# A change to a kernel

A Trainium2 kernel in raw Bass. Each change is traced through the code before it is run; then its result is given, and at the end why.

## The inputs

From the reference program:

~~~python
D_MODEL = 1024
BATCH = 1
SEQ = 256
DEPTH = 1
DEC_BATCH = 8
DEC_SEQ = 8
PAST_LEN = 2048
PAGE_SIZE = 128
DN_HEADS = 8
DN_DK = 128
DN_DV = 128
DN_CONV = 4
DN_CHUNK = 64
GM_WIDTH = 1024
GM_GROUPS = 8
GM_CHUNK = 128
N_EXPERTS = 32
TOP_K = 4
D_EXPERT = 1024
SWIGLU_LIMIT = 7.0
SWIGLU_ALPHA = 1.702
MOE_BLOCK = 128
PLE_DIM = 256
EPS = 1e-6
QK_W = DN_HEADS * DN_DK
V_W = DN_HEADS * DN_DV
QKV_W = 2 * QK_W + V_W
IN_SIZES = (QKV_W, DN_HEADS, DN_HEADS, V_W, GM_WIDTH, GM_WIDTH, D_MODEL, D_MODEL)
IN_COLS = sum(IN_SIZES)
kernel_name = 'hybrid_gdn_chunkmlp_moe_step'
~~~

The reference program's inputs, by name, type and shape:

~~~text
x_prompt: float32 [1, 256, 1024]
x_sample: float32 [8, 8, 1024]
state_delta: float32 [1, 8, 8, 128, 128]
state_conv: float32 [1, 8, 3, 3072]
p_prompt: float32 [1, 1, 256, 256]
p_sample: float32 [1, 8, 8, 256]
norm1_g: float32 [1, 1024]
w_in: float32 [1, 1024, 8208]
conv_w: float32 [1, 4, 3072]
a_log: float32 [1, 8]
dt_bias: float32 [1, 8]
dn_norm_g: float32 [1, 128]
w_proj_a: float32 [1, 1024, 1024]
gm_ln_g: float32 [1, 1024]
gm_ln_b: float32 [1, 1024]
gm_ws: float32 [1, 8, 128, 128]
gm_bs: float32 [1, 8, 128]
w_proj_b: float32 [1, 1024, 1024]
w_out: float32 [1, 1024, 1024]
norm2_g: float32 [1, 1024]
router_w: float32 [1, 1024, 32]
router_b: float32 [1, 32]
moe_w1: float32 [1, 32, 1024, 2048]
moe_b1: float32 [1, 32, 2048]
moe_w2: float32 [1, 32, 1024, 1024]
moe_b2: float32 [1, 32, 1024]
norm3_g: float32 [1, 1024]
ple_w: float32 [1, 256, 1024]
ple_gate_w: float32 [1, 1024, 1024]
final_norm_g: float32 [1024]
~~~

## The kernel

This version passes the check below. Parts that the changes do not touch are left out, as marked.

~~~python
from contextlib import ExitStack
import numpy as np
import concourse.bass as bass
from concourse import mybir
F32 = mybir.dt.float32
BF16 = mybir.dt.bfloat16
I32 = mybir.dt.int32
U32 = mybir.dt.uint32
ALU = mybir.AluOpType
ACT = mybir.ActivationFunctionType
AX = mybir.AxisListType
P = 128
D = 1024
KD = D // P
SEQ, DB, DS = 256, 8, 8
TOK = SEQ + DB * DS
TILES = ((0, 128), (128, 128), (256, 64))
H = 8
QKV = 3 * D
FT = QKV // P
TAPS = 4
G = 8
NE, TOPK = 32, 4
SLOTS = 64
MAXB = NE + TOK * TOPK // SLOTS
PLE = 256
EPS = 1e-6
LIMIT, ALPHA = 7.0, 1.702
COL_AB, COL_GATE, COL_U, COL_V, COL_MA, COL_MB = 3072, 3088, 4112, 5136, 6160, 7184
LEVELS = (7, 7, 3)
FAR = 16384.0
CONST = {}
def _constants():
    i = np.arange(P)
    row, col = i[:, None], i[None, :]
    same8 = (row // DS == col // DS)
    parts = [("ident", row == col), ("ones", np.ones((P, P))),
             ("tri", col >= row), ("tri8", (col >= row) & same8), ("same8", same8),
             ("before", row < col)]
    for lev in range(7):
        n = 1 << lev
        parts.append((f"level{lev}", (row // (2 * n) == col // (2 * n)) & ((row // n) % 2 == 0) & ((col // n) % 2 == 1)))
    parts += [("seq8", row // DS == i[None, :DB]),
              ("slot", np.broadcast_to(i[None, :] % SLOTS, (P, P))),
              ("block", np.broadcast_to(i[None, :SLOTS], (P, SLOTS))),
              ("expert", np.broadcast_to(i[None, :NE], (P, NE))),
# ... lines 47 to 49 left out
    at, out = 0, []
# ... lines 51 to 55 left out
CONSTS = _constants()
NCONST = CONSTS.shape[1]
def hybrid_layer(nc, t):
    ctx = ExitStack()
    with ctx:
        sems = {}
        def sem(name):
            if name not in sems:
                sems[name] = ctx.enter_context(nc.semaphore(name))
            return sems[name]
        arena_words = 53000
        arena = ctx.enter_context(nc.sbuf_tensor("arena", [P, arena_words], F32))
        top = [0]
        def region(words):
            at = top[0]
            top[0] += words
            assert top[0] <= arena_words, top[0]
            return at
        def view(at, *dims):
            n = int(np.prod(dims))
            v = arena[:, at:at + n]
            if len(dims) == 1:
                return v
            names = "abcd"[:len(dims)]
            return v.rearrange(f"p ({' '.join(names)}) -> p {' '.join(names)}",
                               **{k: d for k, d in zip(names, dims)})
        UNIT = 4096
        slot_at = [region(UNIT) for _ in range(6)]
        FRONT_SLOTS = 2
# ... lines 85 to 94 left out
        def cst(name, rows=P, cols=None):
            at, n = CONST[name]
            return arena[0:rows, cst_at + at:cst_at + at + (n if cols is None else cols)]
        ident = cst("ident")
# ... lines 99 to 101 left out
        qkvT = view(qkv_at, FT, TOK)
        gateT = view(gate_at, KD, TOK)
        uT = view(u_at, KD, TOK)
        vtok = view(slot_at[2], 3, D)
        oT = view(qkv_at, H, TOK)
        maT = view(slot_at[2] + 3 * D, H, TOK)
        mbT = view(slot_at[2] + 3 * D + H * TOK, H, TOK)
        rs = view(slot_at[2], 2 * H, TOK)
        ZW = 3 + SEQ + DB * (3 + DS)
        CW = ZW - 3
# ... lines 112 to 121 left out
        def heads(at):
            return view(at, H, P)
        DBm, AT, mT, X, XT, W, rT, r = [heads(scratch + i * 1024) for i in range(8)]
        Al = [DBm, r]
        qd, kd, qS = [heads(x_at + i * 1024) for i in range(3)]
        GR, S, S0x = [heads(big_at + i * 1024) for i in range(3)]
        S0 = [view(v_at + i * 1024, DB, P) for i in range(3)] + [view(big_at + 2048, DB, P)]
        sgm = view(scratch, KD, TOK)
# ... lines 130 to 132 left out
        WT = view(scratch + 5120, G, P)
        WT8 = view(scratch + 6144, G, 64)
# ... lines 135 to 139 left out
        sm = [small_at]
        def small(*dims):
            n = int(np.prod(dims))
            v = view(sm[0], *dims) if len(dims) > 1 else arena[:, sm[0]:sm[0] + n]
            sm[0] += n
            assert sm[0] <= small_at + 1100
            return v
# ... lines 147 to 156 left out
        gce = small(3, 16)
        dcol = small(3, 8)
        gend = small(3, 8)
        tA = small(3, 8)
        tB = small(3, 8)
        msum = small(3)
        mvar = small(3)
        mrs = small(3)
        g_conv = colsT[:, 0:FT * TAPS].rearrange("p (t f) -> p t f", f=FT)
        g1, g2, g3 = (colsT[:, 96 + 8 * i:104 + 8 * i] for i in range(3))
        dng = colsT[:, 120:121]
        mo = [hT_at]
        uslot3 = 5
        def moe(*dims):
            n = int(np.prod(dims))
            v = view(mo[0], *dims) if len(dims) > 1 else arena[:, mo[0]:mo[0] + n]
            mo[0] += n
            assert mo[0] <= small_at
            return v
# ... lines 176 to 216 left out
        ps = ctx.enter_context(nc.psum_tensor("ps", [P, 8, 512], F32))
        pj = [ps[:, 0, :], ps[:, 1, :]]
        def pair(b, n=P):
            return ps[:, b:b + 2, :].rearrange("p a (h c) -> p (a h) c", c=P)[:, :, 0:n]
        G01, G23, G45 = (lambda n=P: pair(2, n)), (lambda n=P: pair(4, n)), (lambda n=P: pair(6, n))
# ... lines 222 to 228 left out
        NCH = len(chunk_src)
        C_GATE, C_U, C_V, C_MA, C_MB, C_PA, C_PB, C_WO = 6, 8, 10, 12, 14, 16, 18, 20
        landed = [sem(f"weights_landed{s}") for s in range(6)]
        used = [sem(f"weights_used{s}") for s in range(6)]
        N_QKV, N_AB, N_GATE, N_U, N_V, N_MA, N_MB, N_YA, N_YB, N_WO, N_END = (
            0, 24, 25, 33, 41, 47, 55, 63, 71, 79, 85)
        free_at = [4 * (c + 1) for c in range(6)]
        for n0, per in ((N_GATE, 4), (N_U, 4), (N_V, 3), (N_MA, 4), (N_MB, 4), (N_YA, 4), (N_YB, 4), (N_WO, 3)):
# ... lines 237 to 239 left out
        def bank_wait(pe, n):
            if n >= 2:
                pe.wait_ge(bank_free[n % 2], n // 2)
        def evacuated(eng, n):
            eng.wait_ge(bank_free[n % 2], n // 2 + 1)
        def chunk_wait(eng, c):
            eng.wait_ge(landed[c % FRONT_SLOTS], 16 * (c // FRONT_SLOTS + 1))
        before = [len([c for c in range(NCH) if c % FRONT_SLOTS == s]) for s in range(6)]
        uslot = [(u + 2) % 6 for u in range(6)]
        class Chain:
            def __init__(self, eng, s):
                self.eng, self.s, self.n = eng, s, 0
            def __call__(self, ins):
                self.n += 1
                ins.then_inc(self.s, 1)
            def wait(self):
                self.eng.wait_ge(self.s, self.n)
            def link(self, ins):
                self(ins)
                self.wait()
# ... lines 260 to 277 left out
            def chunk(c):
                sp.wait_ge(proj_done, free_at[c - FRONT_SLOTS])
                sp.dma_start(slots[c % FRONT_SLOTS], chunk_src[c]).then_inc(landed[c % FRONT_SLOTS], 16)
# ... lines 281 to 285 left out
                sp.wait_ge(sem("S0_new"), h + 1)
                sp.dma_start(t["out_sd_s"][0, :, h].rearrange("b k v -> k b v"), S0[h % 4]).then_inc(sem(f"S0_stored{h % 4}"), 16)
            chunk(C_PA + 1)
            sp.wait_ge(sem("o_normed"), 3)
# ... lines 290 to 311 left out
            def unit_src(e, u):
                if u < 4:
                    return t["moe_w1"][0, e, u * 256:(u + 1) * 256, :].rearrange("(k p) n -> p k n", p=P)
                return t["moe_w2"][0, e, (u - 4) * 512:(u - 3) * 512, :].rearrange("(k p) n -> p k n", p=P)
            def unit_dst(u):
                return slots[uslot[u]].rearrange("p k n -> p (k n)").rearrange("p (k n) -> p k n", k=2 if u < 4 else 4)
# ... lines 318 to 359 left out
            def fill_old(n):
                if n >= 3:
                    pool.wait_ge(sem("conv_done"), n - 2)
                    pool.wait_ge(sem("last3_done"), 2 * (n - 2))
                pool.wait_ge(sem("old_turned"), n // 4 + 1)
                zs = zpad[n % 3][:, 3 + SEQ:].rearrange("p (b j) -> p b j", b=DB)
                pool.tensor_copy(zs[:, :, 0:3], oldT[:, n, :].rearrange("p (b j) -> p b j", b=DB)).then_inc(sem("old_filled"), 1)
            def keep_last(n):
                evacuated(pool, n)
                zs = zpad[n % 3][:, 3 + SEQ:].rearrange("p (b j) -> p b j", b=DB)
                pool.tensor_copy(last3[:, n, 0:3], zpad[n % 3][:, SEQ:SEQ + 3]).then_inc(sem("last3_done"), 1)
                pool.tensor_copy(last3[:, n, 3:27].rearrange("p (b j) -> p b j", b=DB), zs[:, :, DS:DS + 3]).then_inc(sem("last3_done"), 1)
# ... lines 372 to 382 left out
            def load_state(i):
                pool.dma_start(S0[i % 4], t["state_delta"][0, :, i % H].rearrange("b k v -> k b v")).then_inc(sem(f"S0_in{i % 4}"), 16)
# ... lines 385 to 395 left out
                    pool.wait_ge(sem("kS_done"), 1)
# ... lines 397 to 411 left out
                pool.wait_ge(sem("kS_head"), i - 3)
# ... lines 413 to 417 left out
                pool.wait_ge(sem("u_ready"), 3)
# ... lines 419 to 423 left out
            pool.wait_ge(sem("o_normed"), 3)
# ... lines 425 to 440 left out
        def _(pe):
            def mm(out, lhsT, rhs, first, last):
                return pe.matmul(out, lhsT, rhs, start=first, stop=last, skip_group_check=True)
# ... lines 444 to 459 left out
            def features(n, c, m, rhs):
                chunk_wait(pe, c)
                bank_wait(pe, n)
                for k in range(KD):
                    last = mm(pj[n % 2][:, 0:TOK], slots[c % FRONT_SLOTS][:, k, m * P:(m + 1) * P], rhs[:, k, :], k == 0, k == KD - 1)
                last.then_inc(proj_done, 1)
            def rows(n, c, tt, lhs):
                t0, tn = TILES[tt]
                chunk_wait(pe, c)
                bank_wait(pe, n)
                for k in range(KD):
                    last = mm(pj[n % 2][0:tn, :], lhs[:, k, t0:t0 + tn], slots[c % FRONT_SLOTS][:, k, :], k == 0, k == KD - 1)
                last.then_inc(proj_done, 1)
# ... lines 473 to 496 left out
            def fill(count=1):
                for _ in range(count):
                    n = filled[0]
                    filled[0] += 1
                    if n < N_V:
                        features(n, C_GATE + (n - N_GATE) // 4, (n - N_GATE) % 4, hT)
                    elif n < N_MA:
                        rows(n, C_V + (n - N_V) // 3, (n - N_V) % 3, hT)
                    else:
                        features(n, C_MA + (n - N_MA) // 4, (n - N_MA) % 4, hT)
# ... lines 507 to 515 left out
            for tt, (t0, tn) in enumerate(TILES):
# ... lines 517 to 568 left out
                if tt == 1:
                    for h in range(H):
                        mm(G01(tn)[:, h, :], S[:, h, :], qkvT[:, H + h, t0:t0 + tn], True, True)
                        m = mm(G23(tn)[:, h, :], S[:, h, :], qd[:, h, 0:tn], True, True)
                    m.then_inc(sem("kS_done"), 1)
                if tt == 2:
                    for h in range(H):
                        pe.wait_ge(sem(f"S0_in{h % 4}"), 16 * (h // 4 + 1))
                        for b in range(DB):
                            c0 = t0 + DS * b
                            mm(G01()[:, h, DS * b:DS * b + DS], S0[h % 4][:, b, :], qkvT[:, H + h, c0:c0 + DS], True, True)
                            m = mm(G23()[:, h, DS * b:DS * b + DS], S0[h % 4][:, b, :], qd[:, h, DS * b:DS * b + DS], True, True)
                        m.then_inc(sem("kS_head"), 1)
                pe.wait_ge(sem("rT_ready"), tt + 1)
                for h in range(H):
                    m = pe.transpose(G45()[0:tn, h, :], rT[:, h, 0:tn], ident)
                m.then_inc(sem("r_done"), 1)
                pe.wait_ge(sem("r_ready"), tt + 1)
                pe.wait_ge(sem("X_ready"), L0 + LEVELS[tt])
                for h in range(H):
                    m = mm(G01()[0:tn, h, :], XT[0:tn, h, 0:tn], r[0:tn, h, :], True, True)
                m.then_inc(sem("u_done"), 1)
                pe.wait_ge(sem("u_ready"), tt + 1)
                if tt:
                    pe.wait_ge(sem("qS_ready"), tt)
                for h in range(H):
                    m = mm(G23(tn)[:, h, :], W[0:tn, h, :], mT[0:tn, h, 0:tn], True, True)
                m.then_inc(sem("o_done"), 1)
                if tt < 2:
                    for h in range(H):
# ... lines 599 to 605 left out
            for h in range(H):
                pe.wait_ge(sem("uexp_ready"), h + 1)
                if h >= 2:
                    pe.wait_ge(sem("S0_new"), h - 1)
                elif h == 1:
                    pe.wait_ge(sem("o_ready"), 3)
                for a in range(2):
                    mm(ps[:, [6, 4][h % 2] + a, :], kd[0:64, h, :], [X, XT][h % 2][0:64, 4 * a:4 * a + 4, :], True, True).then_inc(sem("S0_product"), 1)
                if h % 2:
                    fill()
            assert filled[0] == N_YA
            pe.wait_ge(sem("mlp_in"), 16 * 12)
            for g in range(G):
                pe.transpose(G01()[:, g, :], wnat[:, g, :], ident)
            for g in range(G):
                m = pe.transpose(G23(64)[0:64, g, :], wnat8[0:64, g, :], ident[0:64, 0:64])
            m.then_inc(sem("wT_done"), 1)
            pe.wait_ge(sem("gated_ready"), 1)
            for i in range(8):
                features(N_YA + i, C_PA + i // 4, i % 4, oT)
            pe.wait_ge(sem("vnorm_ready"), 3)
            pe.wait_ge(sem("WT_ready"), 2)
            for tt, (t0, tn) in enumerate(TILES):
                for a in range(2):
                    for g in range(4 * a, 4 * a + 4):
                        wt = WT[:, g, :] if tt < 2 else WT8[0:64, g, :]
                        m = mm(ps[:, 2 + 2 * tt + a, P * (g % 4):P * (g % 4) + tn], vtok[0:tn, tt, g * P:(g + 1) * P], wt, True, True)
                    m.then_inc(sem("mix_done"), 1)
            pe.wait_ge(sem("us_ready"), 6)
            for i in range(8):
                features(N_YB + i, C_PB + i // 4, i % 4, uT)
            pe.wait_ge(sem("merged"), KD)
# ... lines 638 to 661 left out
            pe.wait_ge(sem("blocks_ready"), 1)
            mm(ps[0:NE, 4, 8:9], cst("tri", NE, NE), cnt[0:NE, 4:5], True, True).then_inc(sem("through_done"), 1)
            pe.wait_ge(sem("rank_ready"), 3)
            for tt, (t0, tn) in enumerate(TILES):
# ... lines 666 to 675 left out
            def select(value):
                pe.wait_ge(sem("psel_ready"), value)
                for tt, (t0, tn) in enumerate(TILES):
                    for g in range(2):
                        m = mm(ps[64 * g:64 * g + 64, 3, :], Psel[0:tn, tt, :], h2[0:tn, tt, 512 * g:512 * g + 512], tt == 0, tt == 2)
                m.then_inc(sem("sel_done"), 1)
            def turn_rows(value):
                pe.wait_ge(sem("xsel_ready"), value)
                for j in range(4):
                    m = pe.transpose(ps[:, 5, P * j:P * j + P], xsel[:, P * j:P * j + P], ident)
                m.then_inc(sem("xT_done"), 1)
            def combine(tt, y_value, free_value):
                t0, tn = TILES[tt]
                if tt == 0:
                    pe.wait_ge(sem("ysb_ready"), y_value)
                    pe.wait_ge(sem("pgT_ready"), y_value)
                pe.wait_ge(sem("comb_free"), free_value)
                for g in range(2):
                    m = mm(ps[:, 6 + g, :], PgT[64 * g:64 * g + 64, t0:t0 + P], y_sb[64 * g:64 * g + 64, :], True, True)
                m.then_inc(sem("comb_done"), 1)
# ... lines 696 to 779 left out
        def _(act):
            ch = Chain(act, sem("act_chain"))
            ACTF = nc.scalar.activation
# ... lines 783 to 793 left out
            def silu_part(n):
                act.wait_ge(sem("conv_done"), n + 1)
                if n >= 2:
                    act.wait_ge(sem("silu_done"), 2 * (n - 1))
                ACTF(sg[n % 2][:, 0:CW], cv[n % 2][:, 0:CW], ACT.Sigmoid).then_inc(sem("sig_done"), 1)
            act.wait_ge(sem("zpad_zero"), 3)
            for n in range(FT):
# ... lines 801 to 810 left out
                if 0 <= m < 2 * H:
                    act.wait_ge(sem("sumsq_done"), m + 1)
                    ACTF(rs[:, m, :], ps[:, 2 + m % 6, 0:TOK], ACT.Copy).then_inc(sem("ln_done"), 1)
            silu_part(FT - 1)
            act.wait_ge(sem("ab_in"), 48)
# ... lines 816 to 821 left out
            ch.link(ACTF(rs, rs, ACT.Ln, bias=cst("eps")))
            ACTF(rs[:, 0:H], rs[:, 0:H], ACT.Exp, bias=cst("qscale"), scale=-0.5).then_inc(sem("rs_ready"), 1)
            ACTF(rs[:, H:2 * H], rs[:, H:2 * H], ACT.Exp, scale=-0.5).then_inc(sem("rs_ready"), 1)
            left = [N_GATE]
            def keep(count=1):
                for _ in range(count):
                    n = left[0]
                    left[0] += 1
                    act.wait_ge(proj_done, n + 1)
                    if N_V <= n < N_MA:
                        half, tt = divmod(n - N_V, 3)
                        tn = TILES[tt][1]
                        if n == N_V:
                            act.wait_ge(sem("qk_normed"), 2)
                        ACTF(vtok[0:tn, tt, 512 * half:512 * half + 512], pj[n % 2][0:tn, :], ACT.Copy).then_inc(bank_free[n % 2], 1)
                    else:
                        dst = gateT if n < N_U else uT if n < N_V else maT if n < N_MB else mbT
                        i = (n - N_GATE) % 8 if n < N_V else (n - N_MA) % 8
                        ACTF(dst[:, i, :], pj[n % 2][:, 0:TOK], ACT.Copy).then_inc(bank_free[n % 2], 1)
            act.wait_ge(sem("gce_ready"), 1)
            ch(ACTF(dcol, dcol, ACT.Exp))
            ch.link(ACTF(gend, gend, ACT.Exp))
            keep(3)
            act.wait_ge(sem("newrows_stored"), 32)
            for tt, (t0, tn) in enumerate(TILES):
                L0 = sum(LEVELS[:tt])
                act.wait_ge(sem("gcrow_done"), tt + 1)
                if tt:
                    act.wait_ge(sem("qd_ready"), tt)
                    act.wait_ge(sem("rT_ready"), tt)
                ACTF(GR[:, :, 0:tn], G45(tn), ACT.Exp).then_inc(sem("GR_ready"), 1)
                act.wait_ge(sem("dd_ready"), tt + 1)
                ACTF(DBm[0:tn, :, 0:tn], DBm[0:tn, :, 0:tn], ACT.Exp).then_inc(sem("dec_ready"), 1)
                keep()
                act.wait_ge(sem("kt_done"), tt + 1)
# ... lines 857 to 861 left out
                for lev in range(LEVELS[tt]):
                    i = L0 + lev
                    if lev:
                        act.wait_ge(sem("W_done"), i + 1)
                        ACTF(W[0:tn, :, 0:tn], G45(tn)[0:tn], ACT.Copy).then_inc(sem("W_ready"), 1)
                    if lev or tt < 2:
                        keep(2 if lev % 2 and tt < 2 else 1)
                act.wait_ge(sem("r_done"), tt + 1)
                ACTF(r[0:tn], G45()[0:tn], ACT.Copy).then_inc(sem("r_ready"), 1)
                act.wait_ge(sem("u_done"), tt + 1)
                ACTF(W[0:tn], G01()[0:tn], ACT.Copy).then_inc(sem("u_ready"), 1)
                keep()
                act.wait_ge(sem("sumsq_done"), 2 * H + tt + 1)
                ACTF(rT[:, :, 0:tn], G01(tn), ACT.Ln, bias=cst("eps"), scale=1.0 / P).then_inc(sem("ln_done"), 1)
                act.wait_ge(sem("ln_done"), 2 * H + tt + 1)
                ACTF(rT[:, :, 0:tn], rT[:, :, 0:tn], ACT.Exp, scale=-0.5).then_inc(sem("rs_ready"), 1)
            act.wait_ge(sem("o_normed"), 3)
            keep()
            ACTF(sgm, gateT, ACT.Sigmoid).then_inc(sem("branch_sig_ready"), 1)
            keep(3)
            assert left[0] == N_YA
            for n in (N_YA - 1, N_YA - 2):
                evacuated(act, n)
            for tt, (t0, tn) in enumerate(TILES):
                ACTF(vtok[0:tn, tt, :], vtok[0:tn, tt, :], ACT.Gelu, accum_out=msum[0:tn, tt:tt + 1]).then_inc(sem("gelu_ready"), 1)
            ACTF(uT, uT, ACT.Gelu).then_inc(sem("ugelu_ready"), 1)
            for tt, (t0, tn) in enumerate(TILES):
                act.wait_ge(sem("vc_ready"), tt + 1)
                ch.link(ACTF(view(scratch + 6656, D)[0:tn], vtok[0:tn, tt, :], ACT.Square, accum_out=mvar[0:tn, tt:tt + 1]))
            ACTF(mrs, mvar, ACT.Sqrt, bias=cst("eps"), scale=1.0 / D).then_inc(sem("ln_std_ready"), 1)
            ACTF(maT, maT, ACT.Sigmoid).then_inc(sem("branch_sig_ready"), 1)
            ACTF(mbT, mbT, ACT.Sigmoid).then_inc(sem("branch_sig_ready"), 1)
            def rms(ready):
                for tt, (t0, tn) in enumerate(TILES):
                    ready(tt)
                    ch(ACTF(h2[0:tn, tt, :], x[0:tn, tt, :], ACT.Square, accum_out=ssq[0:tn, tt:tt + 1]))
                ch.wait()
                ACTF(rstd, ssq, ACT.Sqrt, bias=cst("eps"), scale=1.0 / D).then_inc(sem("rms_ready"), 1)
            rms(lambda tt: evacuated(act, N_WO + 3 + tt))
            for k in range(KD):
                n = N_END + k
                act.wait_ge(sem("hT_done"), KD + k + 1)
                ACTF(h2T[:, k, :], pj[n % 2][:, 0:TOK], ACT.Copy, scale=g2[:, k:k + 1]).then_inc(bank_free[n % 2], 1)
            for tt, (t0, tn) in enumerate(TILES):
                act.wait_ge(sem("top_ready"), tt + 1)
                ACTF(gates[0:tn, tt, 0:TOPK], top8[0:tn, tt, 0:TOPK], ACT.Exp, bias=gates[0:tn, tt, 7:8],
                     accum_out=gsum[0:tn, tt:tt + 1]).then_inc(sem("gexp_ready"), 1)
            act.wait_ge(sem("tables_ready"), 1)
            nb = act.value_load(tab[0:1, 96 + NE - 1:96 + NE], min_val=1, max_val=MAXB)
            def rows_out(value):
                act.wait_ge(sem("sel_done"), value)
                ACTF(xsel, ps[:, 3, :], ACT.Copy).then_inc(sem("xsel_ready"), 1)
            rows_out(1)
            with act.Fori(0, nb) as b:
                act.wait_ge(sem("glu_gate_ready"), b + 1)
                ACTF(s_sb, g_sb, ACT.Sigmoid, scale=ALPHA).then_inc(sem("glu_sig_ready"), 1)
                rows_out(b + 2)
                act.wait_ge(sem("actT_done"), b + 1)
                ACTF(actT.rearrange("p j c -> p (j c)"), ps[:, 4, :], ACT.Copy).then_inc(sem("actT_ready"), 1)
                act.wait_ge(sem("y_done"), b + 1)
                ACTF(y_sb, ps[:, 2, :], ACT.Copy).then_inc(sem("ysb_ready"), 1)
                act.wait_ge(sem("pgT_done"), b + 2)
                ACTF(PgT[:, 0:TOK], ps[:, 4, 0:TOK], ACT.Copy).then_inc(sem("pgT_ready"), 1)
            rms(lambda tt: act.wait_ge(sem("comb_free"), nb * 3 + 4))
            for k in range(KD + 2):
# ... lines 927 to 940 left out
        def _(dve):
            ch = Chain(dve, sem("dve_chain"))
            TT, TS, STT = dve.tensor_tensor, dve.tensor_scalar, dve.scalar_tensor_tensor
            def over_heads(ap, rows, n):
                return ap.rearrange("p (a c) -> p a c", a=1).broadcast_to([rows, H, n])
# ... lines 946 to 954 left out
            def normalise(k, dst):
                dve.wait_ge(sem("rms_ready"), k)
                ch.link(dve.reciprocal(rstd, rstd))
                for tt, (t0, tn) in enumerate(TILES):
                    yield TS(dst[0:tn, tt, :], x[0:tn, tt, :], rstd[0:tn, tt:tt + 1], None, ALU.mult)
            for m in normalise(1, x):
                m.then_inc(sem("xn_ready"), 1)
            def samples(w):
                return w[:, 3 + SEQ:3 + SEQ + DB * (3 + DS)].rearrange("p (b j) -> p b j", b=DB)[:, :, 0:DS]
            def silu_mul(n):
                dve.wait_ge(sem("sig_done"), n + 1)
                TT(qkvT[:, n, 0:SEQ], cv[n % 2][:, 0:SEQ], sg[n % 2][:, 0:SEQ], ALU.mult).then_inc(sem("silu_done"), 1)
                TT(qkvT[:, n, SEQ:TOK].rearrange("p (b j) -> p b j", b=DB), samples(cv[n % 2]), samples(sg[n % 2]),
                   ALU.mult).then_inc(sem("silu_done"), 1)
# ... lines 969 to 989 left out
            def wide8(ap):
                return ap.rearrange("p (a c) -> p a c", a=1).broadcast_to([P, 3, 8])
# ... lines 992 to 1003 left out
            for i in range(2):
                dve.wait_ge(sem("rs_ready"), i + 1)
                TT(qkvT[:, H * i:H * i + H, :], qkvT[:, H * i:H * i + H, :], rs[:, H * i:H * i + H, :], ALU.mult).then_inc(sem("qk_normed"), 1)
            dve.memset(gce, 0.0).then_inc(sem("zeroed"), 1)
            dve.wait_ge(sem("zeroed"), 5)
            dve.wait_ge(sem("cum_done"), 1)
            ch(dve.tensor_copy(gce[0:64, 2, :], ps[0:64, 7, 32:48]))
            ch.link(dve.tensor_copy(gce[:, 0:2, :], ps[:, 7, 0:32].rearrange("p (a c) -> p a c", a=2)))
            ch(dve.tensor_copy(gend, gce[:, :, 8:16]))
            TT(dcol, gce[:, :, 8:16], gce[:, :, 0:8], ALU.subtract).then_inc(sem("gce_ready"), 1)
            for tt, (t0, tn) in enumerate(TILES):
                L0 = sum(LEVELS[:tt])
# ... lines 1016 to 1021 left out
                TT(X[0:tn, :, 0:tn], over_heads(tri, tn, tn),
                   gg[0:tn, tt, :].rearrange("p (a c) -> p a c", c=1).broadcast_to([tn, H, tn]), ALU.mult).then_inc(sem("RH_ready"), 1)
                dve.wait_ge(sem("GR_ready"), tt + 1)
                if tt:
                    dve.wait_ge(sem("X_ready"), L0)
                for h in range(H):
                    m = TS(DBm[0:tn, h, 0:tn], G45(tn)[0:tn, h, :], gce[0:tn, tt, h:h + 1], 0.0, ALU.subtract, ALU.min)
                m.then_inc(sem("dd_ready"), 1)
                if tt == 0:
                    dve.wait_ge(sem("act_chain"), 9)
                    TT(dcol, dcol, beta, ALU.mult).then_inc(sem("dcol_ready"), 1)
                dve.wait_ge(sem("dec_ready"), tt + 1)
                for h in range(H):
# ... lines 1035 to 1037 left out
                if tt:
                    dve.wait_ge(sem("o_done"), tt)
                    dve.wait_ge(sem("Al_ready"), L0)
                TT(AT[0:tn, :, 0:tn], G01(tn)[0:tn], DBm[0:tn, :, 0:tn], ALU.mult).then_inc(sem("AT_ready"), 1)
                TT(mT[0:tn, :, 0:tn], G23(tn)[0:tn], DBm[0:tn, :, 0:tn], ALU.mult).then_inc(sem("mT_ready"), 1)
                for lev in range(LEVELS[tt]):
                    i = L0 + lev
                    last = lev == LEVELS[tt] - 1
                    if lev == 0:
                        dve.wait_ge(sem("Al_ready"), i + 1)
                        dve.wait_ge(sem("W_done"), i + 1)
                        ch(TT(XT[0:tn, :, 0:tn], over_heads(cst("ident", tn, tn), tn, tn), Al[0][0:tn, :, 0:tn], ALU.subtract))
                        TT(X[0:tn, :, 0:tn], over_heads(cst("ident", tn, tn), tn, tn), G45(tn)[0:tn], ALU.subtract).then_inc(sem("X_ready"), 1)
                    else:
                        dve.wait_ge(sem("D_done"), i - tt)
                        dve.wait_ge(sem("X_ready"), i)
                        if not last:
                            ch(TT(X[0:tn, :, 0:tn], X[0:tn, :, 0:tn], G01(tn)[0:tn], ALU.subtract))
                        TT(XT[0:tn, :, 0:tn], XT[0:tn, :, 0:tn], G23(tn)[0:tn], ALU.subtract).then_inc(sem("X_ready"), 1)
                vT = qkvT[:, 2 * H:3 * H, t0:t0 + tn]
                if tt == 0:
                    dve.tensor_copy(rT[:, :, 0:tn], vT).then_inc(sem("rT_ready"), 1)
                else:
                    if tt == 1:
                        dve.wait_ge(sem("kS_done"), 1)
                    else:
                        dve.wait_ge(sem("kS_head"), H)
                    ch.link(TT(rT[:, :, 0:tn], G01(tn), GR[:, :, 0:tn], ALU.mult))
                    TT(rT[:, :, 0:tn], vT, rT[:, :, 0:tn], ALU.subtract).then_inc(sem("rT_ready"), 1)
                    dve.tensor_copy(qS[:, :, 0:tn], G23(tn)).then_inc(sem("qS_ready"), 1)
                o = oT[:, :, t0:t0 + tn]
                dve.wait_ge(sem("o_done"), tt + 1)
                dve.wait_ge(sem("qd_ready"), tt + 1)
                if tt == 0:
                    ch.link(dve.tensor_copy(o, G23(tn)))
                else:
                    dve.wait_ge(sem("qS_ready"), tt)
                    ch.link(TT(o, qS[:, :, 0:tn], G23(tn), ALU.add))
                TT(qS[:, :, 0:tn], o, o, ALU.mult).then_inc(sem("osq_ready"), 1)
                dve.wait_ge(sem("osq_ready"), tt + 1)
                dve.nop().then_inc(sem("o_ready"), 1)
                if tt == 0:
                    dve.wait_ge(sem("S_done"), 1)
                    dve.tensor_copy(S, G45()).then_inc(sem("S_ready"), 1)
                elif tt == 1:
                    dve.wait_ge(sem("S_done"), 2)
# ... lines 1084 to 1087 left out
                dve.wait_ge(sem("rs_ready"), 2 + tt + 1)
                TT(o, o, rT[:, :, 0:tn], ALU.mult).then_inc(sem("o_normed"), 1)
            for h in range(H):
                dve.wait_ge(sem(f"S0_in{h % 4}"), 16 * (3 + h // 4))
# ... lines 1092 to 1094 left out
                bank = [6, 4][h % 2]
                TT(S0[h % 4].rearrange("p b v -> p (b v)"), S0[h % 4].rearrange("p b v -> p (b v)"),
                   ps[:, bank:bank + 2, :].rearrange("p a c -> p (a c)"), ALU.add).then_inc(sem("S0_new"), 1)
            dve.wait_ge(sem("gelu_ready"), 3)
            ch.link(TS(msum, msum, 1.0 / D, None, ALU.mult))
            for tt, (t0, tn) in enumerate(TILES):
                TS(vtok[0:tn, tt, :], vtok[0:tn, tt, :], msum[0:tn, tt:tt + 1], None, ALU.subtract).then_inc(sem("vc_ready"), 1)
            dve.wait_ge(sem("ln_std_ready"), 1)
            ch.link(dve.reciprocal(mrs, mrs))
            dve.wait_ge(sem("mlp_in"), 16 * 12)
            dve.wait_ge(sem("vc_ready"), 3)
            for tt, (t0, tn) in enumerate(TILES):
                ch.link(STT(vtok[0:tn, tt, :], vtok[0:tn, tt, :], mrs[0:tn, tt:tt + 1], lng[0:tn], ALU.mult, ALU.mult))
                TT(vtok[0:tn, tt, :], vtok[0:tn, tt, :], lnb[0:tn], ALU.add).then_inc(sem("vnorm_ready"), 1)
            dve.wait_ge(sem("branch_sig_ready"), 1)
            dve.wait_ge(sem("o_normed"), 3)
            ch(TT(gateT, gateT, sgm, ALU.mult))
            ch.wait()
            STT(oT, oT, dng, gateT, ALU.mult, ALU.mult).then_inc(sem("gated_ready"), 1)
            dve.wait_ge(sem("wT_done"), 1)
            TT(WT, G01(), over_heads(cst("tri"), P, P), ALU.mult).then_inc(sem("WT_ready"), 1)
            TT(WT8[0:64], G23(64)[0:64], over_heads(cst("tri8", 64, 64), 64, 64), ALU.mult).then_inc(sem("WT_ready"), 1)
            def merge_a(i):
                n = N_YA + i
                dve.wait_ge(proj_done, n + 1)
                dve.wait_ge(sem("gated_ready"), 1)
                TT(mixT[:, i, :], maT[:, i, :], pj[n % 2][:, 0:TOK], ALU.mult).then_inc(bank_free[n % 2], 1)
            dve.wait_ge(sem("branch_sig_ready"), 3)
            for i in range(8):
                merge_a(i)
            dve.wait_ge(sem("ugelu_ready"), 1)
            for tt, (t0, tn) in enumerate(TILES):
                for a in range(2):
# ... lines 1128 to 1135 left out
                    else:
# ... lines 1137 to 1139 left out
                        ch.link(m)
                    TT(uT[:, 4 * a:4 * a + 4, t0:t0 + tn], uT[:, 4 * a:4 * a + 4, t0:t0 + tn], st, ALU.mult).then_inc(sem("us_ready"), 1)
            dve.wait_ge(sem("us_ready"), 6)
            for i in range(8):
                n = N_YB + i
                dve.wait_ge(proj_done, n + 1)
                evacuated(dve, N_YA + 6)
                evacuated(dve, N_YA + 7)
                tmp = [stmp, stmp2][i % 2][:, 0:TOK]
                if i >= 2:
                    dve.wait_ge(sem("merged"), i - 1)
                TT(tmp, mbT[:, i, :], pj[n % 2][:, 0:TOK], ALU.mult).then_inc(bank_free[n % 2], 1)
                evacuated(dve, n)
                TT(mixT[:, i, :], mixT[:, i, :], tmp, ALU.add).then_inc(sem("merged"), 1)
            dve.wait_ge(sem("x_in"), 64)
            for half in range(2):
                for tt, (t0, tn) in enumerate(TILES):
                    n = N_WO + 3 * half + tt
                    dve.wait_ge(proj_done, n + 1)
                    xa = x[0:tn, tt, 512 * half:512 * half + 512]
                    TT(xa, xa, pj[n % 2][0:tn, :], ALU.add).then_inc(bank_free[n % 2], 1)
            for n in (N_WO + 4, N_WO + 5):
                evacuated(dve, n)
# ... lines 1163 to 1166 left out
            for tt, (t0, tn) in enumerate(TILES):
                R = slice(0, tn)
# ... lines 1169 to 1171 left out
                ch(dve.max_index(idx8[R, tt, :].bitcast(U32), top8[R, tt, :], logit[R, tt, :]))
                TS(gates[R, tt, 7:8], top8[R, tt, 0:1], -1.0, None, ALU.mult).then_inc(sem("top_ready"), 1)
                ch.wait()
                ch(dve.tensor_copy(idxf[R, tt, :], idx8[R, tt, :].bitcast(U32)))
# ... lines 1176 to 1192 left out
            for tt, (t0, tn) in enumerate(TILES):
                R = slice(0, tn)
# ... lines 1195 to 1212 left out
            for tt, (t0, tn) in enumerate(TILES):
                R = slice(0, tn)
# ... lines 1215 to 1224 left out
            def pick(b):
                for tt, (t0, tn) in enumerate(TILES):
                    m = TS(Psel[0:tn, tt, :], cst("slot", tn, SLOTS), posb[0:tn, tt, bass.ds(b, 1)] if not isinstance(b, int)
                           else posb[0:tn, tt, b:b + 1], None, ALU.is_equal)
                m.then_inc(sem("psel_ready"), 1)
            def rows_turned(value):
                dve.wait_ge(sem("xT_done"), value)
                TT(xselT.rearrange("p (g j) s -> p g j s", g=2), ps[:, 5, :].rearrange("p (j g s) -> p g j s", j=4, g=2),
                   g2.rearrange("p (g j a) -> p g j a", g=2, a=1).broadcast_to([P, 2, 4, SLOTS]), ALU.mult).then_inc(sem("xselT_ready"), 1)
# ... lines 1234 to 1278 left out
INS = ("x_prompt", "x_sample", "state_delta", "state_conv", "p_prompt", "p_sample", "norm1_g", "w_in", "conv_w",
# ... lines 1280 to 1282 left out
OUTS = (("out_yp", (1, SEQ, D)), ("out_ys", (DB, DS, D)), ("out_sd_p", (1, 1, H, P, P)), ("out_sc_p", (1, 1, TAPS - 1, QKV)),
        ("out_sd_s", (1, DB, H, P, P)), ("out_sc_s", (1, DB, TAPS - 1, QKV)), ("out_gv", (1, DB, DS, D)))
def kernel(**inputs):
# ... lines 1286 to 1289 left out
    for name in INS:
        a = np.ascontiguousarray(inputs[name])
        arrays[f"in_{name}"] = a
        tensors[name] = nc.dram_tensor(f"in_{name}", a.shape, mybir.dt.from_np(a.dtype), kind="ExternalInput").ap()
    arrays["in_consts"] = CONSTS
    tensors["consts"] = nc.dram_tensor("in_consts", CONSTS.shape, F32, kind="ExternalInput").ap()
    for name, shape in OUTS:
        tensors[name] = nc.dram_tensor(name, shape, F32, kind="ExternalOutput").ap()
# ... lines 1298 to 1301 left out
~~~

## The check

Each version is built for the chip and then run in the instruction-level simulator with its race detector on. The run must end, and the outputs must be finite and agree with the reference within bounds. A version can fail by a data race, a semaphore race, a deadlock, NaN or inf, wrong values, a read of memory that it has not written, or a refusal by the build. The simulator fills memory that was never written with NaN and refuses most reads of bytes that still belong to an earlier tile.

## Change 1, to the kernel above

~~~diff
--- before.py
+++ after.py
@@ -40,7 +40,7 @@
     for lev in range(7):
         n = 1 << lev
         parts.append((f"level{lev}", (row // (2 * n) == col // (2 * n)) & ((row // n) % 2 == 0) & ((col // n) % 2 == 1)))
-    parts += [("seq8", row // DS == i[None, :DB]),
+    parts += [("seq8", row % 64 // DS == i[None, :DB]),
               ("slot", np.broadcast_to(i[None, :] % SLOTS, (P, P))),
               ("block", np.broadcast_to(i[None, :SLOTS], (P, SLOTS))),
               ("expert", np.broadcast_to(i[None, :NE], (P, NE))),
@@ -157,6 +157,7 @@
         gce = small(3, 16)
         dcol = small(3, 8)
         gend = small(3, 8)
+        kdec = small(8)
         tA = small(3, 8)
         tB = small(3, 8)
         msum = small(3)
@@ -571,28 +572,35 @@
                         mm(G01(tn)[:, h, :], S[:, h, :], qkvT[:, H + h, t0:t0 + tn], True, True)
                         m = mm(G23(tn)[:, h, :], S[:, h, :], qd[:, h, 0:tn], True, True)
                     m.then_inc(sem("kS_done"), 1)
+                if tt < 2:
+                    pe.wait_ge(sem("rT_ready"), tt + 1)
+                for h in range(H):
+                    m = pe.transpose(G45()[0:tn, h, :], rT[:, h, 0:tn] if tt < 2 else qkvT[:, 2 * H + h, t0:t0 + tn], ident)
+                m.then_inc(sem("r_done"), 1)
                 if tt == 2:
                     for h in range(H):
                         pe.wait_ge(sem(f"S0_in{h % 4}"), 16 * (h // 4 + 1))
-                        for b in range(DB):
-                            c0 = t0 + DS * b
-                            mm(G01()[:, h, DS * b:DS * b + DS], S0[h % 4][:, b, :], qkvT[:, H + h, c0:c0 + DS], True, True)
-                            m = mm(G23()[:, h, DS * b:DS * b + DS], S0[h % 4][:, b, :], qd[:, h, DS * b:DS * b + DS], True, True)
+                        if h >= 2:
+                            pe.wait_ge(sem("kS_read"), h - 1)
+                        for a in range(2):
+                            bank, states = 2 + 2 * (h % 2) + a, S0[h % 4][:, 4 * a:4 * a + 4, :]
+                            mm(ps[0:64, bank, :], qkvT[:, H + h, t0:t0 + tn], states, True, True)
+                            m = mm(ps[64:128, bank, :], qd[:, h, 0:tn], states, True, True)
                         m.then_inc(sem("kS_head"), 1)
-                pe.wait_ge(sem("rT_ready"), tt + 1)
-                for h in range(H):
-                    m = pe.transpose(G45()[0:tn, h, :], rT[:, h, 0:tn], ident)
-                m.then_inc(sem("r_done"), 1)
-                pe.wait_ge(sem("r_ready"), tt + 1)
+                        if h % 4 == 3:
+                            fill()
+                pe.wait_ge(sem("r_ready"), tt + 1 if tt < 2 else 2 + H)
                 pe.wait_ge(sem("X_ready"), L0 + LEVELS[tt])
                 for h in range(H):
                     m = mm(G01()[0:tn, h, :], XT[0:tn, h, 0:tn], r[0:tn, h, :], True, True)
                 m.then_inc(sem("u_done"), 1)
                 pe.wait_ge(sem("u_ready"), tt + 1)
-                if tt:
-                    pe.wait_ge(sem("qS_ready"), tt)
+                if tt == 1:
+                    pe.wait_ge(sem("qS_ready"), 1)
                 for h in range(H):
-                    m = mm(G23(tn)[:, h, :], W[0:tn, h, :], mT[0:tn, h, 0:tn], True, True)
+                    m = mm(G23(tn)[:, h, :], W[0:tn, h, :], mT[0:tn, h, 0:tn], True, tt < 2)
+                    if tt == 2:
+                        m = mm(G23(tn)[:, h, :], r[64:128, h, :], cst("ident")[64:128, 64:128], False, True)
                 m.then_inc(sem("o_done"), 1)
                 if tt < 2:
                     for h in range(H):
@@ -611,18 +619,21 @@
                     pe.wait_ge(sem("o_ready"), 3)
                 for a in range(2):
                     mm(ps[:, [6, 4][h % 2] + a, :], kd[0:64, h, :], [X, XT][h % 2][0:64, 4 * a:4 * a + 4, :], True, True).then_inc(sem("S0_product"), 1)
-                if h % 2:
+                if h % 4 == 3:
                     fill()
             assert filled[0] == N_YA
+            pe.wait_ge(sem("gated_ready"), 1)
+            for i in range(4):
+                features(N_YA + i, C_PA, i, oT)
             pe.wait_ge(sem("mlp_in"), 16 * 12)
+            pe.wait_ge(sem("S0_new"), H)
             for g in range(G):
                 pe.transpose(G01()[:, g, :], wnat[:, g, :], ident)
             for g in range(G):
                 m = pe.transpose(G23(64)[0:64, g, :], wnat8[0:64, g, :], ident[0:64, 0:64])
             m.then_inc(sem("wT_done"), 1)
-            pe.wait_ge(sem("gated_ready"), 1)
-            for i in range(8):
-                features(N_YA + i, C_PA + i // 4, i % 4, oT)
+            for i in range(4, 6):
+                features(N_YA + i, C_PA + 1, i - 4, oT)
             pe.wait_ge(sem("vnorm_ready"), 3)
             pe.wait_ge(sem("WT_ready"), 2)
             for tt, (t0, tn) in enumerate(TILES):
@@ -631,6 +642,8 @@
                         wt = WT[:, g, :] if tt < 2 else WT8[0:64, g, :]
                         m = mm(ps[:, 2 + 2 * tt + a, P * (g % 4):P * (g % 4) + tn], vtok[0:tn, tt, g * P:(g + 1) * P], wt, True, True)
                     m.then_inc(sem("mix_done"), 1)
+            for i in range(6, 8):
+                features(N_YA + i, C_PA + 1, i - 4, oT)
             pe.wait_ge(sem("us_ready"), 6)
             for i in range(8):
                 features(N_YB + i, C_PB + i // 4, i % 4, uT)
@@ -840,6 +853,7 @@
                         ACTF(dst[:, i, :], pj[n % 2][:, 0:TOK], ACT.Copy).then_inc(bank_free[n % 2], 1)
             act.wait_ge(sem("gce_ready"), 1)
             ch(ACTF(dcol, dcol, ACT.Exp))
+            ch(ACTF(kdec[0:64], gce[0:64, 2, 0:8], ACT.Exp))
             ch.link(ACTF(gend, gend, ACT.Exp))
             keep(3)
             act.wait_ge(sem("newrows_stored"), 32)
@@ -866,8 +880,15 @@
                         ACTF(W[0:tn, :, 0:tn], G45(tn)[0:tn], ACT.Copy).then_inc(sem("W_ready"), 1)
                     if lev or tt < 2:
                         keep(2 if lev % 2 and tt < 2 else 1)
-                act.wait_ge(sem("r_done"), tt + 1)
-                ACTF(r[0:tn], G45()[0:tn], ACT.Copy).then_inc(sem("r_ready"), 1)
+                if tt < 2:
+                    act.wait_ge(sem("r_done"), tt + 1)
+                    ACTF(r[0:tn], G45()[0:tn], ACT.Copy).then_inc(sem("r_ready"), 1)
+                else:
+                    keep()
+                    for s, (_, sn) in enumerate(TILES):
+                        ACTF(vtok[0:sn, s, :], vtok[0:sn, s, :], ACT.Gelu, accum_out=msum[0:sn, s:s + 1]).then_inc(sem("gelu_ready"), 1)
+                    ACTF(uT, uT, ACT.Gelu).then_inc(sem("ugelu_ready"), 1)
+                    keep()
                 act.wait_ge(sem("u_done"), tt + 1)
                 ACTF(W[0:tn], G01()[0:tn], ACT.Copy).then_inc(sem("u_ready"), 1)
                 keep()
@@ -876,21 +897,17 @@
                 act.wait_ge(sem("ln_done"), 2 * H + tt + 1)
                 ACTF(rT[:, :, 0:tn], rT[:, :, 0:tn], ACT.Exp, scale=-0.5).then_inc(sem("rs_ready"), 1)
             act.wait_ge(sem("o_normed"), 3)
-            keep()
             ACTF(sgm, gateT, ACT.Sigmoid).then_inc(sem("branch_sig_ready"), 1)
-            keep(3)
+            keep(2)
             assert left[0] == N_YA
             for n in (N_YA - 1, N_YA - 2):
                 evacuated(act, n)
-            for tt, (t0, tn) in enumerate(TILES):
-                ACTF(vtok[0:tn, tt, :], vtok[0:tn, tt, :], ACT.Gelu, accum_out=msum[0:tn, tt:tt + 1]).then_inc(sem("gelu_ready"), 1)
-            ACTF(uT, uT, ACT.Gelu).then_inc(sem("ugelu_ready"), 1)
+            ACTF(maT, maT, ACT.Sigmoid).then_inc(sem("branch_sig_ready"), 1)
+            ACTF(mbT, mbT, ACT.Sigmoid).then_inc(sem("branch_sig_ready"), 1)
             for tt, (t0, tn) in enumerate(TILES):
                 act.wait_ge(sem("vc_ready"), tt + 1)
                 ch.link(ACTF(view(scratch + 6656, D)[0:tn], vtok[0:tn, tt, :], ACT.Square, accum_out=mvar[0:tn, tt:tt + 1]))
             ACTF(mrs, mvar, ACT.Sqrt, bias=cst("eps"), scale=1.0 / D).then_inc(sem("ln_std_ready"), 1)
-            ACTF(maT, maT, ACT.Sigmoid).then_inc(sem("branch_sig_ready"), 1)
-            ACTF(mbT, mbT, ACT.Sigmoid).then_inc(sem("branch_sig_ready"), 1)
             def rms(ready):
                 for tt, (t0, tn) in enumerate(TILES):
                     ready(tt)
@@ -1028,7 +1045,8 @@
                     m = TS(DBm[0:tn, h, 0:tn], G45(tn)[0:tn, h, :], gce[0:tn, tt, h:h + 1], 0.0, ALU.subtract, ALU.min)
                 m.then_inc(sem("dd_ready"), 1)
                 if tt == 0:
-                    dve.wait_ge(sem("act_chain"), 9)
+                    dve.wait_ge(sem("act_chain"), 10)
+                    ch.link(TS(kdec[0:64], kdec[0:64], -1.0, None, ALU.mult))
                     TT(dcol, dcol, beta, ALU.mult).then_inc(sem("dcol_ready"), 1)
                 dve.wait_ge(sem("dec_ready"), tt + 1)
                 for h in range(H):
@@ -1057,21 +1075,29 @@
                 vT = qkvT[:, 2 * H:3 * H, t0:t0 + tn]
                 if tt == 0:
                     dve.tensor_copy(rT[:, :, 0:tn], vT).then_inc(sem("rT_ready"), 1)
-                else:
-                    if tt == 1:
-                        dve.wait_ge(sem("kS_done"), 1)
-                    else:
-                        dve.wait_ge(sem("kS_head"), H)
+                elif tt == 1:
+                    dve.wait_ge(sem("kS_done"), 1)
                     ch.link(TT(rT[:, :, 0:tn], G01(tn), GR[:, :, 0:tn], ALU.mult))
                     TT(rT[:, :, 0:tn], vT, rT[:, :, 0:tn], ALU.subtract).then_inc(sem("rT_ready"), 1)
                     dve.tensor_copy(qS[:, :, 0:tn], G23(tn)).then_inc(sem("qS_ready"), 1)
+                else:
+                    dve.wait_ge(sem("r_done"), 3)
+                    for h in range(H):
+                        dve.wait_ge(sem("kS_head"), h + 1)
+                        bank = 2 + 2 * (h % 2)
+                        mask8 = cst("seq8").rearrange("p (a c) -> p a c", c=1)
+                        TT(X, ps[:, bank:bank + 2, :].rearrange("p a (b v) -> p (a b) v", v=P), mask8.broadcast_to([P, DB, P]),
+                           ALU.mult).then_inc(sem("kS_read"), 1)
+                        dve.wait_ge(sem("kS_read"), h + 1)
+                        ch.link(dve.tensor_reduce(r[:, h, :], X.rearrange("p b v -> p v b"), AX.X, ALU.add))
+                        STT(r[0:64, h, :], r[0:64, h, :], kdec[0:64, h:h + 1], G45()[0:64, h, :], ALU.mult, ALU.add).then_inc(sem("r_ready"), 1)
                 o = oT[:, :, t0:t0 + tn]
                 dve.wait_ge(sem("o_done"), tt + 1)
                 dve.wait_ge(sem("qd_ready"), tt + 1)
-                if tt == 0:
+                if tt != 1:
                     ch.link(dve.tensor_copy(o, G23(tn)))
                 else:
-                    dve.wait_ge(sem("qS_ready"), tt)
+                    dve.wait_ge(sem("qS_ready"), 1)
                     ch.link(TT(o, qS[:, :, 0:tn], G23(tn), ALU.add))
                 TT(qS[:, :, 0:tn], o, o, ALU.mult).then_inc(sem("osq_ready"), 1)
                 dve.wait_ge(sem("osq_ready"), tt + 1)
@@ -1095,32 +1121,39 @@
                 bank = [6, 4][h % 2]
                 TT(S0[h % 4].rearrange("p b v -> p (b v)"), S0[h % 4].rearrange("p b v -> p (b v)"),
                    ps[:, bank:bank + 2, :].rearrange("p a c -> p (a c)"), ALU.add).then_inc(sem("S0_new"), 1)
+                if h == 1:
+                    dve.wait_ge(sem("branch_sig_ready"), 1)
+                    dve.wait_ge(sem("o_normed"), 3)
+                    ch.link(TT(gateT, gateT, sgm, ALU.mult))
+                elif h == 4:
+                    STT(oT, oT, dng, gateT, ALU.mult, ALU.mult).then_inc(sem("gated_ready"), 1)
             dve.wait_ge(sem("gelu_ready"), 3)
             ch.link(TS(msum, msum, 1.0 / D, None, ALU.mult))
             for tt, (t0, tn) in enumerate(TILES):
                 TS(vtok[0:tn, tt, :], vtok[0:tn, tt, :], msum[0:tn, tt:tt + 1], None, ALU.subtract).then_inc(sem("vc_ready"), 1)
-            dve.wait_ge(sem("ln_std_ready"), 1)
-            ch.link(dve.reciprocal(mrs, mrs))
-            dve.wait_ge(sem("mlp_in"), 16 * 12)
-            dve.wait_ge(sem("vc_ready"), 3)
-            for tt, (t0, tn) in enumerate(TILES):
+            def norm_v(tt):
+                tn = TILES[tt][1]
+                if tt == 0:
+                    dve.wait_ge(sem("ln_std_ready"), 1)
+                    ch.link(dve.reciprocal(mrs, mrs))
+                    dve.wait_ge(sem("mlp_in"), 16 * 12)
+                    dve.wait_ge(sem("vc_ready"), 3)
                 ch.link(STT(vtok[0:tn, tt, :], vtok[0:tn, tt, :], mrs[0:tn, tt:tt + 1], lng[0:tn], ALU.mult, ALU.mult))
                 TT(vtok[0:tn, tt, :], vtok[0:tn, tt, :], lnb[0:tn], ALU.add).then_inc(sem("vnorm_ready"), 1)
-            dve.wait_ge(sem("branch_sig_ready"), 1)
-            dve.wait_ge(sem("o_normed"), 3)
-            ch(TT(gateT, gateT, sgm, ALU.mult))
-            ch.wait()
-            STT(oT, oT, dng, gateT, ALU.mult, ALU.mult).then_inc(sem("gated_ready"), 1)
-            dve.wait_ge(sem("wT_done"), 1)
-            TT(WT, G01(), over_heads(cst("tri"), P, P), ALU.mult).then_inc(sem("WT_ready"), 1)
-            TT(WT8[0:64], G23(64)[0:64], over_heads(cst("tri8", 64, 64), 64, 64), ALU.mult).then_inc(sem("WT_ready"), 1)
             def merge_a(i):
                 n = N_YA + i
                 dve.wait_ge(proj_done, n + 1)
                 dve.wait_ge(sem("gated_ready"), 1)
                 TT(mixT[:, i, :], maT[:, i, :], pj[n % 2][:, 0:TOK], ALU.mult).then_inc(bank_free[n % 2], 1)
             dve.wait_ge(sem("branch_sig_ready"), 3)
-            for i in range(8):
+            for i in range(4):
+                merge_a(i)
+                if i:
+                    norm_v(i - 1)
+            dve.wait_ge(sem("wT_done"), 1)
+            TT(WT, G01(), over_heads(cst("tri"), P, P), ALU.mult).then_inc(sem("WT_ready"), 1)
+            TT(WT8[0:64], G23(64)[0:64], over_heads(cst("tri8", 64, 64), 64, 64), ALU.mult).then_inc(sem("WT_ready"), 1)
+            for i in range(4, 6):
                 merge_a(i)
             dve.wait_ge(sem("ugelu_ready"), 1)
             for tt, (t0, tn) in enumerate(TILES):
@@ -1140,6 +1173,8 @@
                         ch.link(m)
                     TT(uT[:, 4 * a:4 * a + 4, t0:t0 + tn], uT[:, 4 * a:4 * a + 4, t0:t0 + tn], st, ALU.mult).then_inc(sem("us_ready"), 1)
             dve.wait_ge(sem("us_ready"), 6)
+            for i in range(6, 8):
+                merge_a(i)
             for i in range(8):
                 n = N_YB + i
                 dve.wait_ge(proj_done, n + 1)
~~~

### Trace

1. Hunks in order.
 - `seq8`: mask becomes `row % 64 // DS`, so rows 64..127 repeat rows 0..63.
 - `kdec = small(8)`: eight new words.
 - PE tt=2: value transposes into G45 (banks 6,7) come first. Products of S0 go to banks 2,3 (even h) and 4,5 (odd h) under `kS_read`. Two fills are added, `r_ready` is awaited at 10, and the o product gains a second matmul.
 - PE tail: two fills instead of four; YA features split 4/2/2; `S0_new` >= 8 before `wT`.
 - ACT: `kdec` Exp; tt=2 loses the r copy and gains Gelu of vtok and uT with two keeps; sigmoids of maT and mbT move forward.
 - DVE: chain count 10; `kdec` negated; new tt=2 reduction; gating inside the S0 loop; `norm_v` interleaved with `merge_a`.

2. Mask and arithmetic. Row t of `ps[0:64, bank]` holds k_t times every state b; row 64+t holds qd_t times them. h=0, a=0 covers b=0..3 in bank 2, a=1 covers b=4..7 in bank 3. `"p a (b v) -> p (a b) v"` gives [128, 8, 128], matching the mask broadcast. Row 72 is 72%64//8 = 1, the sequence of token 8. The reduce over "p v b" leaves one state's product per row. `kdec` is -exp(gce[.., 0:8]), where the old code multiplied by exp of the cumulative gate in GR; `r[0:64] = r*kdec + G45` is v minus the decayed kS. qd is already scaled, so rows 64..127 need no factor. The values agree. Other users of `seq8` stand in lines left out (`_constants` too); with 64-row use the mask is unchanged there.

3. G45 at tt=2. The `rT_ready` wait is gone. Which earlier read of banks 6,7 could be open? ACT copies G45 to W per level with `W_ready`. The D product that consumes W must follow that copy, though PE's level lines are left out. `qkvT[:, 2*H+h, 256:320]` is [128,64], giving [64,128] out, and was finished by silu long before. The next write to 6,7 is `S0_product` h=0, after PE's `r_ready` >= 10, which comes after every STT read of G45.

4. Banks 2..5 at tt=2. The old loop also wrote G01 and G23 at this point, starting with h=0, so the first write is no earlier for either pair. h=2 rewrites 2,3 after `kS_read` >= 1, the read of h=0; h=3 awaits 2; h=7 awaits 6. The u product into 2,3 and o into 4,5 follow `r_ready` >= 10, and each STT follows its `kS_read` wait. The removed `qS_ready` wait at tt=2 is replaced by this.

5. `r_ready`: ACT adds 1 and 2, DVE adds 8. Can a DVE increment meet PE's wait for 2? DVE's first needs `kS_head` 1, which PE gives only after tt=1's wait for 2. The values cannot mix. `rT_ready` now ends at 2, and printed waits ask at most 2. `qS_ready` ends at 1, and the printed waits ask 1.

6. DVE scratch. X is overwritten at tt=2 after `D_done` of the last level; u uses XT only. r also serves as `Al[1]`; its W product precedes that `D_done`. X of h+1 is written after `ch.link` on the reduce; the reduce follows its own `kS_read` wait; STT follows the link. TT and STT each take one PSUM tensor, which VectorE permits.

7. The o pair: `W[0:tn]` against `mT[0:tn]` sits on rows 0..63, then `r[64:128]` against `cst("ident")[64:128, 64:128]` on rows 64..127, both into G23[:, h, :]. Accumulation: start, then no start; the next head's start clears bank bits, but this head is complete. Values are right. Bank hazard: the Trainium skill's PSUM page says TensorE writes from different row tiles into one bank × quadrant may collide, and nothing but queue order separates these two. For plain order, matmuls start and complete in program order, but the page names row tiles as the exception. `combine` keeps its two row halves in banks 6 and 7. This stays open: a hazard on silicon; whether the simulator's conflict check sees two accesses of one engine does not follow from the printed lines.

8. Column halves of the kS products, `ps[0:64]` and `ps[64:128]` in one bank, use all 128 rows with different column tiles, which the same skill page permits; `select` has that form too.

9. Fills and keeps. Old PE S0 loop: 4 fills; new: 2 in kS (h=3,7) plus 2. Old ACT tail: 1+3 keeps; new: 2 at tt=2 plus 2. Totals match 38 units. PE's h=3 fill needs DVE's `kS_read` 2, which needs no ACT step beyond the levels. ACT then reaches `u_done` after at most the h=7 fill. No cycle.

10. Early Gelu: `evacuated` no longer precedes it. Printed keeps up to there number 3+12+12+3+1 = 31; the passing total of 38 implies about one more per tile on lines left out, so the last keep is near n=58, and at least past 54. That keep waited for a PE unit whose `bank_wait` proved unit n-2 evacuated. vtok ends at n=46 and uT at 40, so both are complete.

11. `act_chain` 9 to 10: one Exp was inserted before gend's link, so 10 means dcol, kdec and gend are all done. `gce_ready` orders kdec's input. The small total cannot be formed; the growth is 8 words.

12. DVE S0 loop at h=1 waits `branch_sig_ready` 1; ACT gives it after `o_normed` 3 and before its keep(2). At h=4 the gating follows a linked multiply. PE's YA 0..3 wait on `gated_ready`, and C_PA was awaited the same way. `merge_a(0)` needs three sigmoids, issued before ACT waits for `vc_ready`. `norm_v(0)` needs `ln_std_ready`, which needs only vc. DVE merges 4,5 before the mix; PE units 69,70 need banks freed by units 67,68 (i=4,5); DVE merges 6,7 after `us_ready` 6, which does not depend on them. `mlp_in` was formerly awaited before any YA unit, so it cannot hang on one.

13. Moved writes: `merge_a(0)` and `merge_a(1)` now write mixT before wnat's transposes and before lng and lnb are read. mixT's address is in lines left out, so an overlap is not decided. maT is read later for i=6,7: words 4992..5632 past `slot_at[2]`, in a slot that also carries mbT, read until `merged`; a weight load there must already await that.

14. PE `wT` into banks 2..5: `S0_new` >= 8 closes the odd-head reads of 4,5; `gated_ready` implies `o_normed`, hence ACT's Ln read of G01.

15. Weighing: no printed line shows a certain fault. The riskiest access is the second o matmul on rows 64..127 into an open bank, followed by mixT's unseen place. The riskiest new data read, `r[64:128]`, is closed by `pe.wait_ge(sem("r_ready"), ... 2 + H)`. The version is expected to pass, with a bank conflict or data race as the main alternative.

Verdict before the run: it passes the check (chance of passing: 69 in 100).

### Result

The version failed with a data race.

~~~text
PsumBankConflict: PSUM bank conflict (core 0): PE WRITE(ps) and the earlier PE WRITE(ps) both use PSUM bank 4, partitions 0-31, and nothing orders them: the earlier instruction is PE instruction #1138 and engine PE is only synchronized with PE instructions through #1137. PSUM collision: two Tensor Engine matmuls from different row tiles (stationary operands at SBUF partitions 0 and 64, tiling mode 64x128) write the same PSUM bank quadrant (partitions 0-127 and 0-127) without ordering. The PE array runs different row tiles of one tiling mode concurrently; on trn2 this is NRT error 1004 (PSUM_COLLISION) at 4 or more fp32 columns per matmul and silently wrong sums at 1-2 columns.
Prior Instruction I-2006 :  PE Matmult wait:S[u_ready]>=3 out=[dt.float32@ps_set+2048:[[4096, 128], [1, 64]]] in=[dt.float32@arena_set+18432:[[53000, 64], [1, 64]], dt.float32@arena_set+21504:[[53000, 64], [1, 128]]] start_tensor_calc=True stop_tensor_calc=False tile_size=(64, 128) tile_position=(0, 0) 
Current Instruction I-2007 :  PE Matmult out=[dt.float32@ps_set+2048:[[4096, 128], [1, 64]]] in=[dt.float32@arena_set+3416640:[[53000, 64], [1, 64]], dt.float32@arena_set+3415552:[[53000, 64], [1, 128]]] start_tensor_calc=False stop_tensor_calc=True tile_size=(64, 128) tile_position=(64, 0) 
~~~

## Trying a fix

Step 7 already named this hazard: `W[0:tn]` against `mT` runs at tile position (0, 0) and `r[64:128]` at (64, 0), both into bank 4, with nothing ordering #1138 and its successor. The repair must take the second product out of row tile 64; `ident[:, 64:128]` is zero in rows 0..63, so all of `r` may be the operand.

~~~diff
--- before.py
+++ after.py
@@ -601,5 +601,5 @@
                     m = mm(G23(tn)[:, h, :], W[0:tn, h, :], mT[0:tn, h, 0:tn], True, tt < 2)
                     if tt == 2:
-                        m = mm(G23(tn)[:, h, :], r[64:128, h, :], cst("ident")[64:128, 64:128], False, True)
+                        m = mm(G23(tn)[:, h, :], r[:, h, :], ident[:, 64:128], False, True)
                 m.then_inc(sem("o_done"), 1)
                 if tt < 2:
~~~

The second product now spans 128 rows from partition 0, as `select` mixes 128-row and 64-row products into bank 3 in the passing kernel. Rows 0..63 of `r` are finite, covered by `r_ready` 10, and add only zeros. Accumulation flags and semaphore counts stay. The main risk is a later fault this one hid: the unseen place of `mixT` against `wnat`, `lng` or `lnb`, or another early access in the tail. Chance of passing: 73 in 100.

The patched version passed the check.

The run confirms that the pair was the fault and that no later fault hid behind it; the patched version was not run on a chip. The patch cures the fault and keeps the whole change. "The repair must take the second product out of row tile 64" is too strong: a semaphore wait between the row tiles would also order them.

## Why change 1 failed

The deciding rule is in the message and the Trainium skill's PSUM page: different row tiles of one tiling mode may not write one bank × quadrant unordered. The page measured error 1004 at 4 or more fp32 columns, and each matmul here has 64, so a chip run would be expected to report it. Before the change each head had one matmul here, and VectorE added `qS` from SBUF.

The trace in hindsight. Step 7 found the pair and cited the rule, then left it open: "whether the simulator's conflict check sees two accesses of one engine does not follow from the printed lines". The check stated at the outset includes a race detector, and the rule step 7 cited excludes queue order for row tiles. With 64 rows each at partitions 0 and 64 and 64 columns, every condition was printed, and the pair occurs on every schedule. Step 15's "no printed line shows a certain fault" is false, since the two printed matmul lines show it. It then forecast a pass with this hazard unclosed and called it only the riskiest access.

Step 13's undecided place of `mixT` is unchanged in the patched version; the simulator met no fault there. Step 10's 31 recounts correctly (3+12+12+3+1), and step 9's moved fills and keeps balance.

To carry over. When a change issues two matmuls from different row tiles of one tiling mode, accumulating or not, check whether they write one PSUM bank and quadrant with no wait between them; queue order on TensorE does not order different row tiles.
